# A change to a kernel

A Trainium2 kernel in Tile. Each change is traced through the code before it is run; then its result is given, and at the end why.

## The inputs

From the reference program:

~~~python
D_MODEL = 1024
BATCH = 1
SEQ = 1024
DEPTH = 1
N_MEM = 256
EPS = 1e-6
S5_WIDTH = D_MODEL // 2
S5_GROUP = 16
S5_GROUPS = S5_WIDTH // S5_GROUP
S5_STATE = 64
DT_MIN = 1e-3
DT_MAX = 1e-1
M_WIDTH = D_MODEL // 2
M_HEADS = 4
M_HEAD_DIM = M_WIDTH // M_HEADS
M_CONV = 4
M_CHUNK = 128
X_HEADS = 4
X_HEAD_DIM = D_MODEL // X_HEADS
D_FF = ((8 * D_MODEL // 3 + 255) // 256) * 256
FFN_CONV = 3
IN_WIDTHS = (S5_WIDTH, M_WIDTH, M_WIDTH, M_WIDTH, M_WIDTH, M_HEADS, M_HEADS, 2 * D_MODEL)
IN_WIDTH = sum(IN_WIDTHS)
kernel_name = "hybrid_s5_mlstm_gated_xattn_convffn"
~~~

The reference program's inputs, by name, type and shape:

~~~text
x: float32 [1, 1024, 1024]
mem: float32 [1, 256, 1024]
mix_norm_g: float32 [1, 1024]
w_in: float32 [1, 1024, 4616]
s5_lam_re: float32 [1, 32, 64]
s5_lam_im: float32 [1, 32, 64]
s5_b_re: float32 [1, 32, 64, 16]
s5_b_im: float32 [1, 32, 64, 16]
s5_c_re: float32 [1, 32, 16, 64]
s5_c_im: float32 [1, 32, 16, 64]
s5_d: float32 [1, 32, 16]
s5_log_dt: float32 [1, 32]
s5_w_glu: float32 [1, 512, 512]
s5_b_glu: float32 [1, 512]
m_conv_w: float32 [1, 4, 1024]
m_conv_b: float32 [1, 1024]
m_b_i: float32 [1, 4]
m_b_f: float32 [1, 4]
m_norm_g: float32 [1, 512]
w_br_s5: float32 [1, 512, 1024]
w_br_m: float32 [1, 512, 1024]
b_gate: float32 [1, 2048]
w_out: float32 [1, 1024, 1024]
x_norm_g: float32 [1, 1024]
mem_norm_g: float32 [1, 1024]
x_wq: float32 [1, 1024, 1024]
x_wkv: float32 [1, 1024, 2048]
x_wo: float32 [1, 1024, 1024]
f_norm_g: float32 [1, 1024]
f_w_up: float32 [1, 1024, 5632]
f_conv_w: float32 [1, 3, 5632]
f_conv_b: float32 [1, 5632]
f_w_down: float32 [1, 2816, 1024]
final_norm_g: float32 [1024]
~~~

## The kernel

This version passes the check below. Parts that the changes do not touch are left out, as marked.

~~~python
from contextlib import ExitStack
import functools
import math
import concourse.bass as bass
import concourse.tile as tile
from concourse import mybir
from concourse._compat import with_exitstack
from concourse.masks import make_identity
F32 = mybir.dt.float32
F32R = mybir.dt.float32r
I32 = mybir.dt.int32
AF = mybir.ActivationFunctionType
ALU = mybir.AluOpType
AX = mybir.AxisListType
PSUM = bass.MemoryType.PSUM
DRAM = bass.MemoryType.DRAM
P = 128
T = 1024
D = 1024
KD = D // P
NCH = T // P
EPS = 1e-6
MAGIC = 12582912.0
# ... lines 24 to 27 left out
DFF = 2816
NF = DFF // P
NH = 4
GROUPS = 32
CHG = 16
STATES = 64
BLK = 8
NBLK = T // BLK
PAIRS = GROUPS // 2
QP = 4
NS = 24
NV = 4
NR = 4
NZ = 6
NY = 18
NWARM = 8
ORDER = (
    "p0 r0 v0 p1 v1 g0 p2 r1 j0 m0 j1 m1 j2 m2 p3 s0 j3 m3 s1 s3 s2 y0 a0 a1 r2 a2 a3 r3 a4 y1 "
    "y2 y3 a5 a6 a7 "
).split()
QKV = (
    "k0 v0 q2 k1 v1 q3 k2 v2 k3 q4 v3 k4 v4 q5 k5 v5 v6 k6 v7 q6 k7 a0 a1 q7 "
).split()
COLS = {}
_at = 0
# ... lines 53 to 59 left out
NCOLS = _at
def _f32r(v):
    import numpy as np
    b = np.float32(v).view(np.uint32).astype(np.int64)
    b = (b + 0x800) & ~0xFFF
    return float(np.uint32(b).view(np.float32))
# ... lines 66 to 69 left out
def hybrid_layer(ctx: ExitStack, tc: tile.TileContext, a):
    nc = tc.nc
    cp = ctx.enter_context(tc.tile_pool(name="cp", bufs=1))
    sp = ctx.enter_context(tc.tile_pool(name="sp", bufs=1))
    wp = ctx.enter_context(tc.tile_pool(name="wp", bufs=2))
    sm = ctx.enter_context(tc.tile_pool(name="sm", bufs=1))
    pm = ctx.enter_context(tc.tile_pool(name="pm", bufs=1, space=PSUM))
    dr = ctx.enter_context(tc.tile_pool(name="dr", bufs=1, space=DRAM))
    seq = [0]
    def nm(s):
        seq[0] += 1
        return f"{s}_{seq[0]}"
    def S(dt=F32, shape=(P, T)):
        return sp.tile(list(shape), dt, tag="S", bufs=NS, name=nm("S"))
    def R(dt=F32):
        return sp.tile([P, T], dt, tag="R", bufs=NR, name=nm("R"))
    def Z(dt=F32):
        return sp.tile([P, T], dt, tag="Z", bufs=NZ, name=nm("Z"))
    def Y(dt=F32):
        return Yw(dt)[:, :512]
    def Yw(dt=F32):
        return sp.tile([P, 520], dt, tag="Y", bufs=NY, name=nm("Y"))
    def VV(dt=F32):
        return sp.tile([P, 1032], dt, tag="VV", bufs=NV, name=nm("VV"))
    def psM():
        return pm.tile([P, T], F32, tag="M", bufs=2, name=nm("M"))
    def psA():
        return pm.tile([P, 512], F32, tag="A", bufs=4, name=nm("A"))
    def small(shape, tag, bufs=1, dt=F32):
        return sm.tile(list(shape), dt, tag=tag, bufs=bufs, name=nm(tag))
    V, A, G, PE = nc.vector, nc.scalar, nc.gpsimd, nc.tensor
    cols = cp.tile([P, NCOLS], F32, name="cols")
    A.dma_start(out=cols[:, :KD], in_=a["cols"][:, :KD])
    A.dma_start(out=cols[:, KD:], in_=a["cols"][:, KD:])
    def col(name, i=0, n=1):
        o, _ = COLS[name]
        return cols[:, o + i : o + i + n]
    ident = cp.tile([P, P], F32, name="ident")
    make_identity(nc, ident)
    ones = cp.tile([P, 1], F32, name="ones")
    G.memset(ones, 1.0)
    mask = cp.tile([P, P], F32, name="mask")
# ... lines 112 to 114 left out
    ctab = cp.tile([P, NBLK], F32, name="ctab")
    G.iota(ctab, pattern=[[1, NBLK]], base=0, channel_multiplier=0,
           allow_small_or_imprecise_dtypes=True)
    delta = cp.tile([P, CHG], F32, name="delta")
    V.tensor_tensor(out=delta[0:32], in0=ident[0:32, 0:CHG], in1=ident[0:32, CHG : 2 * CHG], op=ALU.add)
    halfpi = cp.tile([P, 1], F32, name="halfpi")
    V.memset(halfpi, math.pi / 2)
    mhalf = cp.tile([P, 8], F32, name="mhalf")
    V.memset(mhalf, -0.5)
    warm = cp.tile([P, P], F32, name="warm")
# ... lines 125 to 128 left out
    class Halves:
        def __init__(self, tiles):
            self.tiles = tiles
        def __getitem__(self, key):
            w = key[1]
            i = w.start // 512
            return self.tiles[i][:, w.start - 512 * i : w.stop - 512 * i]
    def split(hi, lo, src, lo_eng=None):
        A.copy(out=hi, in_=src)
        (lo_eng or V).tensor_tensor(out=lo, in0=src, in1=hi.bitcast(F32), op=ALU.subtract)
    wcount = [0]
    low = [V, V]
    def load_w(src, shape, alloc=None):
        fw = shape[0] * shape[1]
        raw = wp.tile([P, T], F32, tag="WR", name=nm("WR"))[:, :fw]
        nc.sync.dma_start(out=raw.rearrange("p (k n) -> p k n", k=shape[0]), in_=src)
        if alloc is None:
            hi = wp.tile([P, T], F32R, tag="WH", name=nm("WH"))[:, :fw]
            lo = wp.tile([P, T], F32R, tag="WL", name=nm("WL"))[:, :fw]
        else:
            hi, lo = alloc(F32R)[:, :fw], alloc(F32R)[:, :fw]
        wcount[0] += 1
        split(hi, lo, raw, low[wcount[0] % 2])
        return (hi.rearrange("p (k n) -> p k n", k=shape[0]),
                lo.rearrange("p (k n) -> p k n", k=shape[0]))
    def gemm_part(ps, wk, xh, xl, width, first, last):
        wh, wl = wk
        spans = [(s, min(s + 512, width)) for s in range(0, width, 512)]
        for lhsT, rhs, is_first, is_last in ((wh, xh, True, False), (wh, xl, False, False), (wl, xh, False, True)):
            for s, e in spans:
                PE.matmul(ps[:, s:e], lhsT, rhs[:, s:e], start=first and is_first, stop=last and is_last)
    def ntile(src, xs, nk=KD, width=T):
        wh, wl = load_w(src, (nk, P))
        ps = psM()
        for k in range(nk):
            gemm_part(ps, (wh[:, k, :], wl[:, k, :]), xs[k][0], xs[k][1], width, k == 0, k == nk - 1)
        return ps
    def rstd_col(sq, n, out, more=(), alloc=None):
        ntt = out.shape[1]
        t = small([P, 8], "ms", 2)
        if more:
            pss = [psA() for _ in range(ntt)]
            for i, s_ in enumerate([sq[0], *more]):
                for j in range(ntt):
                    PE.matmul(pss[j][:, 0:1], s_[:, j * P : j * P + P], ones[:, 0:1], start=i == 0, stop=i == len(more))
            for j in range(ntt):
                V.tensor_scalar(out=t[:, j : j + 1], in0=pss[j][:, 0:1], scalar1=1.0 / n, scalar2=EPS, op0=ALU.mult, op1=ALU.add)
        else:
            ps = (alloc or psA)()
            for j in range(ntt):
                PE.matmul(ps[:, j : j + 1], sq[j // 4][:, (j % 4) * P : (j % 4) * P + P], ones[:, 0:1], start=True, stop=True)
            V.tensor_scalar(out=t[:, :ntt], in0=ps[:, :ntt], scalar1=1.0 / n, scalar2=EPS, op0=ALU.mult, op1=ALU.add)
        G.tensor_tensor(out=out, in0=t[:, :ntt], in1=mhalf[:, :ntt], op=ALU.pow)
    def bcast_col(cvec, halves):
        for i, ps in enumerate(halves):
            for j in range(4):
                PE.matmul(ps[:, j * P : (j + 1) * P], cvec[:, 4 * i + j : 4 * i + j + 1].broadcast_to([P, P]),
                          ident, start=True, stop=True)
    def rstd_bc(rcol, out):
        h = [psA(), psA()]
        bcast_col(rcol, h)
        for i in range(2):
            A.copy(out=out[:, 512 * i : 512 * i + 512], in_=h[i])
    def sq_acc(acc, x, first):
        if first:
            A.activation(out=acc, in_=x, func=AF.Square)
        else:
            t = Y()[:, : x.shape[1]]
            A.activation(out=t, in_=x, func=AF.Square)
            V.tensor_tensor(out=acc, in0=acc, in1=t, op=ALU.add)
    def scaled_split(x, g, hi, lo):
        A.activation(out=hi, in_=x, func=AF.Copy, scale=g)
        V.scalar_tensor_tensor(out=lo, in0=x, scalar=g, in1=hi.bitcast(F32), op0=ALU.mult, op1=ALU.subtract)
        return hi, lo
    v_tiles = [VV() for _ in range(4)]
    vt4 = [v.rearrange("p (c h d) -> p c h d", c=2, h=NH) for v in v_tiles]
    for v in vt4:
        G.memset(v[:, :, :, P : P + 1], 1.0)
    def vone(c, h):
        return vt4[c // 2][:, c % 2, h, :]
# ... lines 209 to 211 left out
    for k in range(KD):
        wh, wl = load_w(a["w_u"][k].unsqueeze(1), (1, 384))
        xr = R()
        xh, xl = S(F32R), S(F32R)
        hx.append((xh, xl))
        halves = [slice(0, 512), slice(512, T)]
        parts = [halves] if k else [[halves[0]], [halves[1]]]
        for p_ in parts:
            w = slice(p_[0].start, p_[-1].stop)
            nc.sync.dma_start(out=xr[:, w], in_=a["xT"][k][:, w])
            scaled_split(xr[:, w], col("mix_g", k), xh[:, w], xl[:, w])
        for i in range(2):
            sq_acc(sqs[i], xr[:, halves[i]], k == 0)
        for p_ in parts:
            for w_, x_, f, l in ((wh, xh, True, False), (wh, xl, False, False), (wl, xh, False, True)):
                for j in range(3):
                    for h in p_:
                        PE.matmul(pus[j][h.start // 512], w_[:, 0, j * P : (j + 1) * P], x_[:, h],
                                  start=k == 0 and f, stop=k == KD - 1 and l)
    r1 = cp.tile([P, 8], F32, name="r1")
    rb = R()
    Ud = dr.tile([GROUPS, CHG, BLK * NBLK], F32, name="Ud")
    Yd = dr.tile([4, P, T], F32, name="Yd")
    Kd = dr.tile([GROUPS, CHG, 7 * CHG + P], F32, name="Kd")
    for j in range(4):
        if j == 3:
            p3 = ntile(a["w_in"][0], hx)
            pus.append([p3[:, :512], p3[:, 512:]])
        u = R()
        uv = u.rearrange("p (s c) -> p c s", s=BLK)[:, :, ::-1]
        for i in range(2):
            uh = uv[:, 64 * i : 64 * i + 64]
            A.copy(out=uh, in_=pus[j][i].rearrange("p (c s) -> p c s", s=BLK))
            if j == 0 and i == 0:
                rstd_col(sqs, D, r1)
                rstd_bc(r1, rb)
# ... lines 248 to 267 left out
    def frac(dst, src, tmp):
        V.tensor_scalar(out=tmp, in0=src, scalar1=MAGIC, scalar2=-MAGIC, op0=ALU.add, op1=ALU.add)
        V.tensor_tensor(out=dst, in0=src, in1=tmp, op=ALU.subtract)
    def sincos(cos_out, sin_out, f, t1, t2):
        A.activation(out=t1, in_=f, func=AF.Sin, scale=math.pi)
        A.activation(out=t2, in_=f, func=AF.Abs)
        A.activation(out=t2, in_=t2, func=AF.Sin, scale=-math.pi, bias=halfpi)
        V.scalar_tensor_tensor(out=sin_out, in0=t1, scalar=2.0, in1=t2, op0=ALU.mult, op1=ALU.mult)
        V.tensor_tensor(out=t2, in0=t1, in1=t1, op=ALU.mult)
        V.tensor_scalar(out=cos_out, in0=t2, scalar1=-2.0, scalar2=1.0, op0=ALU.mult, op1=ALU.add)
    def cmul(e, re, im, ar, ai, br, bi, t1, t2):
        e.tensor_tensor(out=re, in0=ar, in1=br, op=ALU.mult)
        e.tensor_tensor(out=t1, in0=ai, in1=bi, op=ALU.mult)
        e.tensor_tensor(out=im, in0=ar, in1=bi, op=ALU.mult)
        e.tensor_tensor(out=t2, in0=ai, in1=br, op=ALU.mult)
        e.tensor_tensor(out=re, in0=re, in1=t1, op=ALU.subtract)
        e.tensor_tensor(out=im, in0=im, in1=t2, op=ALU.add)
    BC = S()
# ... lines 286 to 296 left out
    def tv(i, w=PAIRS):
        return tm[:, i * PAIRS : i * PAIRS + w]
# ... lines 299 to 315 left out
    for m in (1, BLK):
        fa, fb, fc, t_ = tv(3), tv(4), tv(5), tv(6)
        V.tensor_scalar_mul(fa, thf, TC1 * m)
        frac(fa, fa, t_)
        V.tensor_scalar_mul(fb, thf, TC2 * m)
        frac(fb, fb, t_)
        V.tensor_scalar_mul(fc, thl, TC1 * m)
        frac(fc, fc, t_)
        V.tensor_tensor(out=fb, in0=fb, in1=fc, op=ALU.add)
        V.scalar_tensor_tensor(out=fb, in0=thf, scalar=TC3 * m, in1=fb, op0=ALU.mult, op1=ALU.add)
        V.scalar_tensor_tensor(out=fb, in0=thl, scalar=TC2 * m, in1=fb, op0=ALU.mult, op1=ALU.add)
        if m == 1:
            V.tensor_tensor(out=f1, in0=fa, in1=fb, op=ALU.add)
            frac(f1, f1, t_)
        else:
            tr = small([P, PAIRS], "tr", 1, F32R)
# ... lines 332 to 372 left out
    def qv(t):
        return t.rearrange("p (q c) -> p q c", q=QP)
    def q4(t):
        return t.rearrange("p (q j h) -> p q j h", q=QP, j=BLK)
    def s5_params(qi):
        q0 = qi * QP
        def bco(x):
            return bcv[:, x, q0 : q0 + QP, :].unsqueeze(2).broadcast_to([P, QP, BLK, CHG])
        def pwo(x, j0):
            return pw[:, x, j0 : j0 + BLK, q0 : q0 + QP].rearrange("p j q -> p q j").unsqueeze(3).broadcast_to([P, QP, BLK, CHG])
        ab = [Y(), Y()]
        t_ = [Y(), Y()]
        hj = [t.rearrange("p (q h j) -> p q j h", q=QP, j=BLK) for t in (*ab, *t_)]
        cmul(V, hj[0], hj[1], bco(0), bco(1), pwo(0, 0), pwo(1, 0), hj[2], hj[3])
        abt = []
        for x in range(2):
            pt = psA()
            for q in range(QP):
                PE.transpose(pt[:, q * P : (q + 1) * P], qv(ab[x])[:, q], ident)
            t = Y()
            A.copy(out=t, in_=pt)
            abt.append(qv(t))
        ca = [Y(), Y()]
        t_ = [Y(), Y()]
        cmul(V, q4(ca[0]), q4(ca[1]), bco(2), bco(3), pwo(0, 1), pwo(2, 1), q4(t_[0]), q4(t_[1]))
        kk = Y()
        bd = kk[:, :256].rearrange("p (x q g h) -> p x q g h", x=2, q=QP, g=2)
        G.memset(kk[:, :256], 0.0)
        for x in range(2):
            for g in range(2):
                rows = slice(64 * g, 64 * g + 64)
                A.copy(out=bd[rows, x, :, g, :], in_=bcv[rows, x, q0 : q0 + QP, :])
        pk = psA()
# ... lines 406 to 420 left out
        for g in range(2):
            e = Y()
            for x in range(2):
                A.copy(out=e[64 * x : 64 * x + 64], in_=ca[x][64 * g : 64 * g + 64])
            es.append(qv(e))
        return abt, es
    def s5_run(qi, abt, es):
# ... lines 428 to 465 left out
        L = NBLK - 1
        sts = []
        for g in range(2):
            st = qv(Y())
            V.memset(st[:, :, 0:1], 0.0)
            rows = slice(64 * g, 64 * g + 64)
            V.tensor_tensor(out=st[0:64, :, 1:], in0=c1_[rows, :, :L], in1=c2_[rows, :, :L], op=ALU.subtract)
            V.tensor_tensor(out=st[64:128, :, 1:], in0=c3_[rows, :, :L], in1=c4_[rows, :, :L], op=ALU.add)
            sts.append(st)
        yt = [Y(), Y()]
        ytv = [t.rearrange("p (s q g h) -> p s q g h", s=4, q=QP, g=2) for t in yt]
# ... lines 477 to 487 left out
        for i in range(2):
            pt = psA()
            for s in range(4):
                PE.transpose(pt[:, s * P : (s + 1) * P], ytv[i][:, s].rearrange("p q g h -> p (q g h)"), ident)
            A.copy(out=yv[:, 4 * i : 4 * i + 4], in_=pt.rearrange("p (s c) -> p s c", s=4))
        nc.sync.dma_start(out=Yd[qi], in_=y)
    gate_if = small([P, 2, NH, NCH], "gate_if")
    KG = ((0, 3), (3, 6), (6, 8))
    def v_half(half):
        wv = []
        for k0, k1 in KG:
            n_ = (k1 - k0) * 260
            raw = wp.tile([P, T], F32, tag="WR", name=nm("WR"))[:, :n_]
            nc.sync.dma_start(out=raw.rearrange("p (k n) -> p k n", n=260), in_=a["w_v"][half, k0:k1].rearrange("k p n -> p k n"))
            hi, lo = S(F32R)[:, :n_], S(F32R)[:, :n_]
            split(hi, lo, raw)
            for k in range(k0, k1):
                wv.append((hi[:, (k - k0) * 260 : (k - k0 + 1) * 260], lo[:, (k - k0) * 260 : (k - k0 + 1) * 260]))
        for tt in range(NCH):
            ps = psM()[:, :260]
            tok = slice(tt * P, tt * P + P)
            for k in range(KD):
                wh, wl = wv[k]
# ... lines 511 to 513 left out
                PE.matmul(ps, xl, wh, start=False, stop=k == KD - 1)
            A.activation(out=vt4[tt // 2][:, tt % 2, 2 * half : 2 * half + 2, :P], in_=ps[:, :256].rearrange("p (h d) -> p h d", h=2),
                         func=AF.Copy, scale=r1[:, tt : tt + 1])
            A.activation(out=gate_if[:, half, :, tt], in_=ps[:, 256:260], func=AF.Copy, scale=r1[:, tt : tt + 1])
    gcol = small([P, 3, 32], "gcol")
    decay = small([P, 32], "decay")
    Rd = dr.tile([2, 32, P], F32, name="Rd")
    DSC = P ** -0.5
    def gate_rows():
        gr = S()
        def row(i):
            return gr[0:32, i * P : (i + 1) * P]
        pg = psA()
        for x in range(2):
            PE.transpose(pg[0:32, x * P : (x + 1) * P], gate_if[:, x].rearrange("p h c -> p (h c)"), ident)
        ig, xf, ls, bcum, aa_, cmax, Mx, tmpr = [row(i) for i in range(8)]
        bi, bf = col("b_i")[0:32], col("b_f")[0:32]
# ... lines 531 to 544 left out
        for i in range(2):
            PE.matmul(pg2[0:1, 32 * i : 32 * i + 32], gm[0:32, i : i + 1], ident[0:32, 0:32], start=True, stop=True)
        mr = S()[:, : 192].rearrange("p (x c) -> p x c", x=6)
        V.tensor_copy(out=mr[0:1, 0:2, :].rearrange("p x c -> p (x c)"), in_=pg2[0:1, 0:64])
        for h in range(NH):
            hs = slice(8 * h, 8 * h + 8)
            V.tensor_tensor_scan(out=mr[0:1, 2, hs], data0=mr[0:1, 0, hs], data1=mr[0:1, 1, hs], initial=0.0,
                                 op0=ALU.add, op1=ALU.max)
        V.memset(mr[0:1, 3, :], 0.0)
        mnv = mr[0:1, 2, :].rearrange("p (h c) -> p h c", h=NH)
        mpv = mr[0:1, 3, :].rearrange("p (h c) -> p h c", h=NH)
        V.tensor_copy(out=mpv[:, :, 1:], in_=mnv[:, :, : NCH - 1])
        V.tensor_tensor(out=mr[0:1, 4, :], in0=mr[0:1, 0, :], in1=mr[0:1, 3, :], op=ALU.add)
        V.tensor_tensor(out=mr[0:1, 4, :], in0=mr[0:1, 4, :], in1=mr[0:1, 2, :], op=ALU.subtract)
# ... lines 559 to 575 left out
        pg4 = psA()
        for i, r_ in enumerate((aa_, ls, ig)):
            PE.transpose(pg4[:, 32 * i : 32 * i + 32], r_, ident[0:32, 0:32])
        V.tensor_copy(out=gcol[:, 0:2].rearrange("p x c -> p (x c)"), in_=pg4[:, 0:64])
        V.tensor_scalar_mul(gcol[:, 2], pg4[:, 64:96], DSC)
    def proj_head(h):
        qk = []
        for i in range(2):
# ... lines 584 to 591 left out
            A.activation(out=acc, in_=acc, func=AF.Silu)
            qk.append(acc)
        ps = ntile(a["w_in"][9 + h], hx)
        so = S()
# ... lines 596 to 598 left out
    def mlstm_head(h, qt, kt, so):
        c8 = slice(8 * h, 8 * h + 8)
        dm, qw = [], []
        for i in range(2):
            d_, q_ = Y(), Y()
            dm.append(d_)
            qw.append(q_)
            c4 = slice(8 * h + 4 * i, 8 * h + 4 * i + 4)
            nc.sync.dma_start(out=d_, in_=Rd[0, c4].rearrange("c t -> (c t)").partition_broadcast(P))
            nc.sync.dma_start(out=q_, in_=Rd[1, c4].rearrange("c t -> (c t)").partition_broadcast(P))
# ... lines 609 to 614 left out
        for i in range(2):
            pt = psA()
            for c in range(4):
                PE.transpose(pt[:, c * P : (c + 1) * P], kt[:, (4 * i + c) * P : (4 * i + c + 1) * P], ident)
            V.tensor_tensor(out=qv(kw[i]), in0=qv(pt),
                            in1=gcol[:, 2, 8 * h + 4 * i : 8 * h + 4 * i + 4].unsqueeze(2).broadcast_to([P, 4, P]), op=ALU.mult)
        def ch(t, c):
            return t[c // 4][:, (c % 4) * P : (c % 4) * P + P]
        def cst(c):
            return Cs[c // 4][:, c % 4, :]
        for c0 in range(0, NCH - 1, 3):
            pc = psA()
            cr = range(c0, min(c0 + 3, NCH - 1))
            for c in cr:
                PE.matmul(pc[:, (c - c0) * 129 : (c - c0 + 1) * 129], ch(kw, c), vone(c, h), start=True, stop=True)
# ... lines 630 to 636 left out
        for i in range(2):
            pq = psA()
            for c in range(4 * i, 4 * i + 4):
                cs_ = slice(c * P, c * P + P)
                PE.matmul(pq[:, (c % 4) * P : (c % 4) * P + P], kt[:, cs_], qt[:, cs_], start=True, stop=True)
            V.scalar_tensor_tensor(out=dm[i], in0=pq, scalar=DSC, in1=dm[i], op0=ALU.mult, op1=ALU.mult)
        sot = [Y(), Y()]
        for i in range(2):
            pt = psA()
            for c in range(4):
                PE.transpose(pt[:, c * P : (c + 1) * P], so[:, (4 * i + c) * P : (4 * i + c + 1) * P], ident)
            A.copy(out=sot[i], in_=pt)
        dc = small([P, 4, NCH], "dc", 2)
        for c0 in range(0, NCH, 2):
            pq = psA()[:, :258].rearrange("p (c d) -> p c d", c=2)
            for c in (c0, c0 + 1):
# ... lines 653 to 669 left out
        for i in range(2):
            V.tensor_tensor(out=qv(sot[i]), in0=qv(sot[i]), in1=dc[:, 3, 4 * i : 4 * i + 4].unsqueeze(2).broadcast_to([P, 4, P]), op=ALU.mult)
            pt = psA()
            for c in range(4):
                PE.transpose(pt[:, c * P : (c + 1) * P], ch(sot, 4 * i + c), ident)
            A.activation(out=ymt[i], in_=pt, func=AF.Copy, scale=col("m_g", h))
        return ymt
    def gate_tile(i, n):
        ps = ntile(a["w_in"][13 + 8 * i + n], hx)
        gt = R()
        V.tensor_tensor(out=gt, in0=ps, in1=rb, op=ALU.mult)
        A.activation(out=gt, in_=gt, func=AF.Sigmoid, bias=col("b_gate", 8 * i + n))
        return gt
    merged, mgs = [], []
    def merge_tile(i, n, ys, gt=None):
        gt = gt or gate_tile(i, n)
        pb = ntile(a["w_br"][i, n], ys, nk=4)
        if i == 1:
            merged.append([Y(), Y()])
            for j in range(2):
                hs = slice(512 * j, 512 * j + 512)
                V.tensor_tensor(out=merged[n][j], in0=gt[:, hs], in1=pb[:, hs], op=ALU.mult)
            return
        hi, lo = S(F32R) if n < 4 else Z(F32R), Halves([Y(F32R), Y(F32R)])
        for j in range(2):
            hs = slice(512 * j, 512 * j + 512)
            m_ = merged[n][j]
            V.tensor_tensor(out=gt[:, hs], in0=gt[:, hs], in1=pb[:, hs], op=ALU.mult)
            V.tensor_tensor(out=m_, in0=m_, in1=gt[:, hs], op=ALU.add)
            split(hi[:, hs], lo[:, hs], m_)
        mgs.append((hi, lo))
    prm, hp, ym, ymf, ysp = {}, {}, {}, {}, {}
    def ym_split(h):
        hi, lo = S(F32R), S(F32R)
        for i in range(2):
            hs = slice(512 * i, 512 * i + 512)
            split(hi[:, hs], lo[:, hs], ymf[h][i])
        ym[h] = (hi, lo)
    def y_load(j):
        y = Z()
        nc.sync.dma_start(out=y, in_=Yd[j])
        A.activation(out=y, in_=y, func=AF.Gelu_apprx_tanh)
        hi, lo = (VV(F32R)[:, :T], VV(F32R)[:, :T]) if j < 2 else (S(F32R), S(F32R))
        split(hi, lo, y)
        ysp[j] = (hi, lo, y)
    for step in ORDER:
# ... lines 716 to 737 left out
    for j in range(4):
        ps = ntile(a["w_glu"][j], ysp, nk=4)
        hi, lo = (S(F32R), S(F32R)) if j < 2 else (VV(F32R)[:, :T], VV(F32R)[:, :T])
        for i in range(2):
            hs = slice(512 * i, 512 * i + 512)
            A.activation(out=ps[:, hs], in_=ps[:, hs], func=AF.Sigmoid, bias=col("b_glu", j))
            y_ = ysp[j][2][:, hs]
            V.tensor_tensor(out=y_, in0=y_, in1=ps[:, hs], op=ALU.mult)
            split(hi[:, hs], lo[:, hs], y_)
        y2.append((hi, lo))
    early.append(gate_tile(0, 1))
    for n in range(KD):
        merge_tile(0, n, y2, early[n] if n < 2 else None)
    X1d = dr.tile([KD, P, T], F32, name="X1d")
    def resid(ws, xs, x_of, g_name, alloc):
# ... lines 753 to 755 left out
        for n in range(KD):
# ... lines 757 to 759 left out
            for j in range(2):
                hs = slice(512 * j, 512 * j + 512)
                xj = xt[:, hs]
                V.tensor_tensor(out=xj, in0=xj, in1=ps[:, hs], op=ALU.add)
# ... lines 764 to 770 left out
            A.dma_start(out=X1d[n], in_=xt)
            xg_.append((hi, lo))
        return xg_, sq
    def x_load(n):
        t = S()
        A.dma_start(out=t, in_=a["xT"][n])
        return t
    x1g, sq1 = resid(a["w_out"], mgs, x_load, "x_g",
                     lambda n: (VV(F32R)[:, :T], VV(F32R)[:, :T]) if n < 2 else (S(F32R), S(F32R)))
    NM = 256
    mhv = []
    mzt = Z()
    msq = [mzt[:, :512]]
    mt_ = mzt[:, 512:]
    for i in range(2):
        mr_ = Z()
        A.dma_start(out=mr_.rearrange("p (k m) -> p k m", k=4), in_=a["memT"][i])
        mh_, ml_ = S(F32R), S(F32R)
        for k4 in range(4):
            w = slice(k4 * NM, (k4 + 1) * NM)
            scaled_split(mr_[:, w], col("mem_g", 4 * i + k4), mh_[:, w], ml_[:, w])
            if i == 0 and k4 == 0:
                A.activation(out=msq[0][:, :NM], in_=mr_[:, w], func=AF.Square)
            else:
                A.activation(out=mt_[:, :NM], in_=mr_[:, w], func=AF.Square)
                V.tensor_tensor(out=msq[0][:, :NM], in0=msq[0][:, :NM], in1=mt_[:, :NM], op=ALU.add)
            mhv.append((mh_[:, w], ml_[:, w]))
    rm = cp.tile([P, 2], F32, name="rm")
    r2 = cp.tile([P, 8], F32, name="r2")
    rmb = cp.tile([P, NM], F32, name="rmb")
    Kt = [(R(F32R), Z(F32R)), (R(F32R), Z(F32R))]
    kv_k = [[t[:, (n % 4) * NM : (n % 4) * NM + NM] for t in Kt[n // 4]] for n in range(KD)]
    qx = []
    def q_tile(n):
        ps = ntile(a["w_q"][n], x1g)
        q0 = S(F32R)
        q_ = [(q0[:, :512], q0[:, 512:]), (Y(F32R), Y(F32R))]
        for j in range(2):
            split(*q_[j], ps[:, 512 * j : 512 * j + 512])
        qx.append(q_)
    def k_tile(n):
        ps = ntile(a["w_k"][n], mhv, width=NM)
        kf = Y()[:, :NM]
        V.tensor_tensor(out=kf, in0=ps[:, :NM], in1=rmb, op=ALU.mult)
        split(*kv_k[n], kf)
    def v_step(pv, k):
        wh, wl = load_w(a["w_vv"][k].unsqueeze(1), (1, D))
        for m in range(2):
            ms = slice(m * P, m * P + P)
            mh_, ml_ = mhv[k][0][:, ms], mhv[k][1][:, ms]
            for lhsT, rhs, f, l in ((mh_, wh, True, False), (mh_, wl, False, False), (ml_, wh, False, True)):
                for j in range(2):
                    PE.matmul(pv[2 * m + j], lhsT, rhs[:, 0, 512 * j : 512 * j + 512], start=k == 0 and f, stop=k == KD - 1 and l)
    low[:] = [V, V]
    q_tile(0)
    q_tile(1)
    rstd_col(msq, D, rm)
    rstd_col(sq1, D, r2)
    pmb = psA()
    for j in range(2):
        PE.matmul(pmb[:, j * P : (j + 1) * P], rm[:, j : j + 1].broadcast_to([P, P]), ident, start=True, stop=True)
    A.copy(out=rmb, in_=pmb[:, :NM])
    r2s = cp.tile([P, 8], F32, name="r2s")
    V.tensor_scalar_mul(r2s, r2, 256.0 ** -0.5)
    r2n = cp.tile([P, 8], F32, name="r2n")
    V.tensor_scalar_mul(r2n, r2, -(256.0 ** -0.5))
    pes = {}
    def att_probs(t0, h):
        ps = psA()
        for i in range(2):
            tok = slice((t0 + i) % 4 * P, ((t0 + i) % 4 + 1) * P)
            for d in range(2):
                (qh, ql), (kh, kl) = qx[2 * h + d][t0 // 4], kv_k[2 * h + d]
                for lhsT, rhs, f, l in ((qh, kh, d == 0, False), (qh, kl, False, False), (ql, kh, False, d == 1)):
                    PE.matmul(ps[:, i * NM : (i + 1) * NM], lhsT[:, tok], rhs, start=f, stop=l)
        mx = small([P, 4, 2], "mx", 3)
        V.reduce_max(out=mx[:, 0], in_=ps.rearrange("p (i m) -> p i m", i=2), axis=AX.X)
        V.tensor_tensor(out=mx[:, 1], in0=mx[:, 0], in1=r2n[:, t0 : t0 + 2], op=ALU.mult)
        pe = wp.tile([P, T], F32, tag="WR", name=nm("WR"))[:, :512] if h % 2 and (t0 or h > 2) else Y()
        for i in range(2):
            A.activation(out=pe[:, i * NM : (i + 1) * NM], in_=ps[:, i * NM : (i + 1) * NM], func=AF.Exp,
                         scale=r2s[:, t0 + i : t0 + i + 1], bias=mx[:, 1, i : i + 1], accum_out=mx[:, 2, i : i + 1])
        V.reciprocal(out=mx[:, 3], in_=mx[:, 2])
        pev = pe.rearrange("p (i m) -> p i m", i=2)
        V.tensor_tensor(out=pev, in0=pev, in1=mx[:, 3].unsqueeze(2).broadcast_to([P, 2, NM]), op=ALU.mult)
        return pe
    pv = [psA() for _ in range(4)]
    for step in QKV:
        n = int(step[1])
        if step[0] == "k":
            k_tile(n)
        elif step[0] == "q":
            q_tile(n)
        elif step[0] == "a":
            pes[n] = att_probs(0, n)
        else:
            v_step(pv, n)
        if step == "v7":
            Vt = [(R(F32R), R(F32R)), (Z(F32R), Z(F32R))]
            for m in range(2):
                for j in range(2):
                    js = slice(512 * j, 512 * j + 512)
                    scaled_split(pv[2 * m + j], rm[:, m : m + 1], Vt[m][0][:, js], Vt[m][1][:, js])
    oT = [(S(F32R), S(F32R)) for n in range(KD)]
    def att_turn(pe):
        pt = psA()
        for m in range(2):
            for i in range(2):
                PE.transpose(pt[:, (2 * m + i) * P : (2 * m + i + 1) * P], pe[:, i * NM + m * P : i * NM + (m + 1) * P], ident)
        pT = VV(F32R)
        ph, pl = pT[:, :512], pT[:, 512:1024]
        split(ph, pl, pt)
        return ph, pl
    def att_values(t0, h, ph, pl):
        w = slice(t0 * P, (t0 + 2) * P)
        po = psA()
        for d in range(2):
            o = po[:, d * NM : (d + 1) * NM]
            ns = slice((2 * h + d) * P, (2 * h + d + 1) * P)
            for m in range(2):
                ms = slice(m * NM, (m + 1) * NM)
                for lhsT, rhs, f, l in ((Vt[m][0], ph, m == 0, False), (Vt[m][0], pl, False, False), (Vt[m][1], ph, False, m == 1)):
                    PE.matmul(o, lhsT[:, ns], rhs[:, ms], start=f, stop=l)
            split(oT[2 * h + d][0][:, w], oT[2 * h + d][1][:, w], o)
    X2d = dr.tile([KD, P, T], F32, name="X2d")
    Gd = dr.tile([NF, P, T], F32, name="Gd")
    Cd = dr.tile([4, P, T], F32, name="Cd")
    H = H0, H1 = slice(0, 512), slice(512, T)
    r3 = cp.tile([P, 8], F32, name="r3")
    x2sq = Z()
    low[:] = [V, V]
    ow, x1 = [], []
    def x1_load(n):
        if n < KD:
            t = S()
            nc.sync.dma_start(out=t, in_=X1d[n])
            x1.append(t)
    def o_load(n):
        ow.append(load_w(a["w_o"][n % KD], (KD, P)))
    def o_tile(half, n):
        hs = H[half]
        wh, wl = ow.pop(0)
        ps = psA() if half else psM()[:, H0]
        for k in range(KD):
            gemm_part(ps, (wh[:, k, :], wl[:, k, :]), oT[k][0][:, hs], oT[k][1][:, hs], 512, k == 0, k == KD - 1)
        xj = x1[n][:, hs]
        V.tensor_tensor(out=xj, in0=xj, in1=ps, op=ALU.add)
        if n == 0:
            A.activation(out=x2sq[:, hs], in_=xj, func=AF.Square)
        else:
            t = Z()[:, H0]
            A.activation(out=t, in_=xj, func=AF.Square)
            V.tensor_tensor(out=x2sq[:, hs], in0=x2sq[:, hs], in1=t, op=ALU.add)
        A.dma_start(out=X2d[n][:, hs], in_=xj)
    def o_norm(half):
        rc = r3[:, 4 * half : 4 * half + 4]
        rstd_col([x2sq[:, H[half]]], D, rc, alloc=psM)
        pb = psM()[:, H0]
        bcast_col(rc, [pb])
        return pb
    def normed(n, half, pb):
        xj = x1[n][:, H[half]]
        V.scalar_tensor_tensor(out=xj, in0=xj, scalar=col("f_g", n), in1=pb, op0=ALU.mult, op1=ALU.mult)
        return xj
    X = {p: [None] * 4 for p in range(1, 8)}
    def put(p, i, f, alloc):
        t = alloc(F32R)
        X[p][i] = hi, lo = t[:, H0], t[:, H1]
        split(hi, lo, f)
    NE, HOLD = 8, 4
    wslot = [6]
    class Pair:
        BANK = {1: 0, 2: 0, 6: 1, 7: 2, 4: 2, 5: 3, 3: 3}
        FRESH = (1, 5, 6, 7)
        def __init__(self, f):
            self.f, self.w, self.banks, self.src, self.n = f, {}, {}, {}, 0
            self.ra = self.rb = None
        def load(self, both):
            r0 = wp.tile([P, T], F32, tag="WR", name=nm("WR"))
            nc.sync.dma_start(out=r0, in_=a["w_up"][self.f, :, :T])
            a11, a12 = r0[:, H0], r0[:, H1]
            self.src = {1: a11, 2: a12}
            if not both:
                return
            if HOLD <= self.f < NE:
                self.ra = Z()
                nc.sync.dma_start(out=self.ra, in_=Cd[self.f - HOLD])
            if self.f < NE:
                a21, a22 = Y(), Y()
                for i, t in enumerate((a21, a22)):
                    nc.sync.dma_start(out=t, in_=a["w_up"][self.f, :, T + 512 * i : T + 512 * i + 512])
            else:
                r1 = S()
                nc.sync.dma_start(out=r1, in_=a["w_up"][self.f, :, T:])
                a21, a22 = r1[:, H0], r1[:, H1]
            s1, s2, s3, s4 = [Y() for _ in range(4)]
            V.tensor_tensor(out=s1, in0=a21, in1=a22, op=ALU.add)
            V.tensor_tensor(out=s2, in0=s1, in1=a11, op=ALU.subtract)
            V.tensor_tensor(out=s3, in0=a11, in1=a21, op=ALU.subtract)
            V.tensor_tensor(out=s4, in0=a12, in1=s2, op=ALU.subtract)
            self.src = {1: a11, 2: a12, 3: s4, 4: a22, 5: s1, 6: s2, 7: s3}
        def weights(self, p):
            k = wslot[0] = (wslot[0] + 1) % 7
            if k in (1, 3, 5):
                hi, lo = Y(F32R), Y(F32R)
            else:
                w = wp.tile([P, T], F32R, tag="WH" if k in (0, 4) else "WL", name=nm("W2"))
                hi, lo = w[:, H0], w[:, H1]
            split(hi, lo, self.src[p])
            self.w[p] = (hi, lo)
        def bank(self, i):
            if i not in self.banks:
                if i in (1, 2):
                    m = psM()
                    self.banks[1], self.banks[2] = m[:, H0], m[:, H1]
                else:
                    self.banks[i] = psA()
            return self.banks[i]
        def product(self, p):
            ps = self.bank(self.BANK[p])
            wh, wl = self.w.pop(p)
            for i in range(4):
                c = slice(i * P, (i + 1) * P)
                xh, xl = X[p][i]
                for lhsT, rhs, f, l in ((wh, xh, p in self.FRESH and i == 0, False), (wh, xl, False, False), (wl, xh, False, i == 3)):
                    PE.matmul(ps, lhsT[:, c], rhs, start=f, stop=l, skip_group_check=True)
            if p == 1:
                self.ra = Z()
            elif p == 7:
                self.rb = S() if self.f < NE else Z()
            ra, rb = self.ra, self.rb
            if p == 1:
                A.copy(out=ra[:, H1], in_=ps)
            elif p == 2:
                A.copy(out=ra[:, H0], in_=ps)
                if HOLD <= self.f < NE:
                    A.dma_start(out=Cd[self.f - HOLD], in_=ra)
            elif p == 7:
                V.tensor_tensor(out=rb[:, H0], in0=ra[:, H1], in1=ps, op=ALU.add)
            else:
                out, in0 = {6: (ra[:, H1], ra[:, H1]), 5: (rb and rb[:, H1], rb and rb[:, H0]), 4: (rb and rb[:, H0], ra[:, H1]),
                            3: (ra[:, H1], ra[:, H1])}[p]
                V.tensor_tensor(out=out, in0=in0, in1=ps, op=ALU.add)
        def conv(self, raw, ct):
            acc = S()
            A.activation(out=acc, in_=raw, func=AF.Identity, scale=col("fcw", 3 * ct + 2), bias=col("fcb", ct))
            for d_ in range(1, 3):
                V.scalar_tensor_tensor(out=acc[:, d_:], in0=raw[:, : T - d_], scalar=col("fcw", 3 * ct + 2 - d_),
                                       in1=acc[:, d_:], op0=ALU.mult, op1=ALU.add)
            return acc
        def finish(self):
            ga = self.conv(self.ra, self.f)
            A.activation(out=ga, in_=ga, func=AF.Gelu_apprx_tanh)
            gb = self.conv(self.rb, NF + self.f)
            V.tensor_tensor(out=gb, in0=ga, in1=gb, op=ALU.mult)
            nc.sync.dma_start(out=Gd[self.f], in_=gb)
    FCH = 2
    def hidden(fs, alloc):
        gs = []
        for f in fs:
            g = alloc()
            nc.sync.dma_start(out=g, in_=Gd[f])
            hi, lo = S(F32R), S(F32R)
            split(hi, lo, g)
            gs.append((hi, lo))
        return gs
    def load_down(fs, alloc):
        return [load_w(a["w_down"][f].unsqueeze(1), (1, T), alloc) for f in fs]
    chunks = [list(range(f, f + FCH)) for f in range(0, NF - 2 * FCH, FCH)]
    pairs = [Pair(f) for f in range(NF)]
    jobs = [(f + i, p) for f in range(0, NE, 2) for p in (1, 2) for i in range(2)]
    jobs += [(f, p) for f in range(NF) for p in ((1, 6, 7, 5, 2, 4, 3) if f >= NE else (6, 7, 5, 4, 3))]
    def weights(k):
        if k < len(jobs):
            f, p = jobs[k]
            if p not in pairs[f].src:
                pairs[f].load(k >= 2 * NE)
            pairs[f].weights(p)
    units = [(t0, h) for t0 in range(0, NCH, 2) for h in range(4)]
    turned = None
    for u in range(len(units)):
        t_ = att_turn(pes.pop(u))
        if u + 2 < len(units):
            pes[u + 2] = att_probs(*units[u + 2])
        if u:
            att_values(*units[u - 1], *turned)
        turned = t_
        if u == 6:
            o_load(0)
            x1_load(0)
            x1_load(1)
        if u >= 8:
            o_load(u - 7)
            x1_load(u - 6)
            o_tile(0, u - 8)
    att_values(*units[-1], *turned)
    for n in range(KD):
        if n < KD - 1:
            o_load(n + 1)
        o_tile(1, n)
        if n == 1:
            pb = o_norm(0)
        if 1 <= n < 7:
            for m in ((), (0,), (1, 2), (3, 4), (5,), (6,), (7,))[n]:
                put(1 + m % 2, m // 2, normed(m, 0, pb), R if m % 2 else VV)
        if n == KD - 2:
            for k in range(3):
                weights(k)
    for k in range(3, 7):
        weights(k)
    pb = o_norm(1)
    def up_job(k):
        f, p = jobs[k]
        pr = pairs[f]
        if k >= 2 * NE:
            if pr.n == 3 and f:
                pairs[f - 1].finish()
            pr.n += 1
        pr.product(p)
    for k in range(2 * NE):
        up_job(k)
        if k + 7 < 2 * NE:
            weights(k + 7)
    t2s = []
    for i in range(4):
        xe, xo = x1[2 * i], x1[2 * i + 1]
        b12, b22 = normed(2 * i, 1, pb), normed(2 * i + 1, 1, pb)
        V.tensor_tensor(out=xe[:, H0], in0=b12, in1=xe[:, H0], op=ALU.subtract)
        t2 = Y()
        V.tensor_tensor(out=t2, in0=b22, in1=xe[:, H0], op=ALU.subtract)
        put(6, i, t2, S)
        t2s.append(t2)
    for k in range(2 * NE, 2 * NE + 2):
        weights(k)
    for i in range(4):
        xe, xo = x1[2 * i], x1[2 * i + 1]
        V.tensor_tensor(out=xe[:, H1], in0=xo[:, H1], in1=xe[:, H1], op=ALU.subtract)
        put(7, i, xe[:, H1], S)
    for i in range(4):
        put(5, i, x1[2 * i][:, H0], S)
    for k in range(2 * NE + 2, 2 * NE + 7):
        weights(k)
    for i in range(4):
        xo = x1[2 * i + 1]
        V.tensor_tensor(out=xo[:, H0], in0=xo[:, H0], in1=t2s[i], op=ALU.subtract)
        put(4, i, xo[:, H0], S)
    for i in range(4):
        put(3, i, x1[2 * i + 1][:, H1], S)
    for k in range(2 * NE, len(jobs)):
        if jobs[k] == (NF - 1, 1):
            nxt = hidden(chunks[0], S), load_down(chunks[0], None)
            x2 = [VV()[:, :T] if n < 4 else R() for n in range(KD)]
            for n in range(KD):
                nc.sync.dma_start(out=x2[n], in_=X2d[n])
        up_job(k)
        weights(k + 7)
    def downs(ws, gs):
        for n in range(KD):
            if n % 2:
                ps = [psA(), psA()]
            else:
                m = psM()
                ps = [m[:, H0], m[:, H1]]
            cs_ = slice(n * P, (n + 1) * P)
            for i, ((wh, wl), (gh, gl)) in enumerate(zip(ws, gs)):
                for lhsT, rhs, f, l in ((wh, gh, i == 0, False), (wh, gl, False, False), (wl, gh, False, i == len(ws) - 1)):
                    for h, w in ((0, H0), (1, H1)):
                        PE.matmul(ps[h], lhsT[:, 0, cs_], rhs[:, w], start=f, stop=l)
            for h, w in ((0, H0), (1, H1)):
                V.tensor_tensor(out=x2[n][:, w], in0=x2[n][:, w], in1=ps[h], op=ALU.add)
    last = list(range(NF - 2 * FCH, NF))
    for c, fs in enumerate(chunks):
        gs, ws = nxt
        if c + 1 < len(chunks):
            nxt = hidden(chunks[c + 1], Z), load_down(chunks[c + 1], S if c % 2 == 0 else None)
        else:
# ... lines 1147 to 1152 left out
    r4 = cp.tile([P, 8], F32, name="r4")
    def down_part(ps, n, w, fs, first, last):
        cs_ = slice(n * P, (n + 1) * P)
        for i in fs:
            gemm_part(ps, (ws[i][0][:, 0, cs_], ws[i][1][:, 0, cs_]), gs[i][0][:, w], gs[i][1][:, w], w.stop - w.start,
                      first and i == fs[0], last and i == fs[-1])
    def span_sum(si, t0, t1, between):
        w, nt = slice(t0, t1), t1 - t0
        sq, more = Z(), []
        pss = {}
# ... lines 1163 to 1171 left out
        for n in range(KD):
            if n == 4 and between is not None:
                between()
            if si == 0:
# ... lines 1176 to 1184 left out
            else:
                t = Y()[:, :nt]
                A.activation(out=t, in_=xh_, func=AF.Square)
                if si == 2 and n > 4:
                    more.append(t)
                else:
                    (G if si < 1 else V).tensor_tensor(out=sq[:, :nt], in0=sq[:, :nt], in1=t, op=ALU.add)
        return sq, more
    def span_norm(on_pool, t0, t1, sq, more):
        w, nt = slice(t0, t1), t1 - t0
        rc = r4[:, t0 // P : t1 // P]
        rstd_col([sq], D, rc, more)
        pb = psA()
        for j in range(nt // P):
            PE.matmul(pb[:, j * P : (j + 1) * P], rc[:, j : j + 1].broadcast_to([P, P]), ident, start=True, stop=True)
        rs = Y()[:, :nt]
        A.copy(out=rs, in_=pb[:, :nt])
# ... lines 1202 to 1211 left out
    ONP = ((1, 2, 4, 5, 7), (1, 4, 6), (1, 4, 7))
    norm = None
    for si, sp_ in enumerate(((0, 512), (512, 768), (768, 1024))):
        sums = span_sum(si, *sp_, norm)
        norm = functools.partial(span_norm, ONP[si], *sp_, *sums)
# ... lines 1217 to 1219 left out
    def c(v):
        return np.ascontiguousarray(v)
    def chan(v):
        return np.asarray(v).reshape(-1, P).T
    w_in = np.asarray(inp["w_in"])[0]
    def ntiles(w):
        k, n = w.shape
        return c(w.reshape(k // P, P, n // P, P).transpose(2, 1, 0, 3))
# ... lines 1228 to 1246 left out
    def pairs(v):
        v = np.asarray(v)[0]
        return v.reshape(PAIRS, 2, STATES, *v.shape[2:]).transpose(1, 2, 0, *range(3, v.ndim + 1)).reshape(P, -1)
# ... lines 1250 to 1268 left out
def build(shapes):
    import concourse.bacc as bacc
    nc = bacc.Bacc("TRN2", target_bir_lowering=False, num_devices=1, dynamic_dma_scratch_size=2048)
    a = {}
    for n, s in shapes.items():
        a[n] = nc.dram_tensor(f"in_{n}_dram", s, F32, kind="ExternalInput").ap()
    a["out"] = nc.dram_tensor("out_0_dram", (KD, P, T), F32, kind="ExternalOutput").ap()
    with tile.TileContext(nc, schedule_with_timeline_sim=True) as tc:
        hybrid_layer(tc, a)
    return nc
def kernel(**inputs):
    import numpy as np
    from concourse.bass_utils import run_bass_kernel_spmd
    o = _layout(inputs)
    nc = build({n: v.shape for n, v in o.items()})
    r = run_bass_kernel_spmd(nc, [{f"in_{n}_dram": v for n, v in o.items()}], core_ids=[0])
    out = r.results[0]["out_0_dram"]
    return np.ascontiguousarray(out.reshape(D, T).T).reshape(1, T, D)
~~~

## The check

Each version is built for the chip and then run in the instruction-level simulator with its race detector on. The run must end, and the outputs must be finite and agree with the reference within bounds. A version can fail by a data race, a semaphore race, a deadlock, NaN or inf, wrong values, a read of memory that it has not written, or a refusal by the build. The simulator fills memory that was never written with NaN and refuses most reads of bytes that still belong to an earlier tile. Tile gives a tile its slot at its first write; tiles of one tag take their slots in the order in which the code first writes them, while other ready work may be reordered; a deadlock over slots is found when the kernel is built.

## Change 1, to the kernel above

~~~diff
--- before.py
+++ after.py
@@ -846,7 +846,7 @@
         mx = small([P, 4, 2], "mx", 3)
         V.reduce_max(out=mx[:, 0], in_=ps.rearrange("p (i m) -> p i m", i=2), axis=AX.X)
         V.tensor_tensor(out=mx[:, 1], in0=mx[:, 0], in1=r2n[:, t0 : t0 + 2], op=ALU.mult)
-        pe = wp.tile([P, T], F32, tag="WR", name=nm("WR"))[:, :512] if h % 2 and (t0 or h > 2) else Y()
+        pe = wp.tile([P, T], F32, tag="WR", name=nm("WR"))[:, :512] if h % 2 and t0 < 4 else Y()
         for i in range(2):
             A.activation(out=pe[:, i * NM : (i + 1) * NM], in_=ps[:, i * NM : (i + 1) * NM], func=AF.Exp,
                          scale=r2s[:, t0 + i : t0 + i + 1], bias=mx[:, 1, i : i + 1], accum_out=mx[:, 2, i : i + 1])
@@ -862,7 +862,7 @@
         elif step[0] == "q":
             q_tile(n)
         elif step[0] == "a":
-            pes[n] = att_probs(0, n)
+            pes.setdefault(0, []).append(att_probs(2 * n, 0))
         else:
             v_step(pv, n)
         if step == "v7":
@@ -873,25 +873,24 @@
                     scaled_split(pv[2 * m + j], rm[:, m : m + 1], Vt[m][0][:, js], Vt[m][1][:, js])
     oT = [(S(F32R), S(F32R)) for n in range(KD)]
     def att_turn(pe):
-        pt = psA()
+        out = []
         for m in range(2):
-            for i in range(2):
-                PE.transpose(pt[:, (2 * m + i) * P : (2 * m + i + 1) * P], pe[:, i * NM + m * P : i * NM + (m + 1) * P], ident)
-        pT = VV(F32R)
-        ph, pl = pT[:, :512], pT[:, 512:1024]
-        split(ph, pl, pt)
-        return ph, pl
-    def att_values(t0, h, ph, pl):
-        w = slice(t0 * P, (t0 + 2) * P)
-        po = psA()
-        for d in range(2):
-            o = po[:, d * NM : (d + 1) * NM]
-            ns = slice((2 * h + d) * P, (2 * h + d + 1) * P)
-            for m in range(2):
-                ms = slice(m * NM, (m + 1) * NM)
+            pt = psA()
+            for i in range(4):
+                PE.transpose(pt[:, i * P : (i + 1) * P], pe[i // 2][:, i % 2 * NM + m * P : i % 2 * NM + (m + 1) * P], ident)
+            pT = VV(F32R)
+            split(pT[:, :512], pT[:, 512:1024], pt)
+            out.append((pT[:, :512], pT[:, 512:1024]))
+        return out
+    def att_values(half, h, probs):
+        w = slice(512 * half, 512 * half + 512)
+        for n in (2 * h, 2 * h + 1):
+            po = psA()
+            ns = slice(n * P, (n + 1) * P)
+            for m, (ph, pl) in enumerate(probs):
                 for lhsT, rhs, f, l in ((Vt[m][0], ph, m == 0, False), (Vt[m][0], pl, False, False), (Vt[m][1], ph, False, m == 1)):
-                    PE.matmul(o, lhsT[:, ns], rhs[:, ms], start=f, stop=l)
-            split(oT[2 * h + d][0][:, w], oT[2 * h + d][1][:, w], o)
+                    PE.matmul(po, lhsT[:, ns], rhs, start=f, stop=l)
+            split(oT[n][0][:, w], oT[n][1][:, w], po)
     X2d = dr.tile([KD, P, T], F32, name="X2d")
     Gd = dr.tile([NF, P, T], F32, name="Gd")
     Cd = dr.tile([4, P, T], F32, name="Cd")
@@ -1046,24 +1045,31 @@
             if p not in pairs[f].src:
                 pairs[f].load(k >= 2 * NE)
             pairs[f].weights(p)
-    units = [(t0, h) for t0 in range(0, NCH, 2) for h in range(4)]
+    units = [(half, h) for half in range(2) for h in range(4)]
+    def probs(u, i):
+        if u < len(units):
+            pes.setdefault(u, []).append(att_probs(4 * units[u][0] + 2 * i, units[u][1]))
+    def first_half(n):
+        if n >= 0:
+            o_load(n + 1)
+            x1_load(n + 2)
+            o_tile(0, n)
     turned = None
     for u in range(len(units)):
-        t_ = att_turn(pes.pop(u))
-        if u + 2 < len(units):
-            pes[u + 2] = att_probs(*units[u + 2])
-        if u:
-            att_values(*units[u - 1], *turned)
-        turned = t_
-        if u == 6:
+        if u == 4:
             o_load(0)
             x1_load(0)
             x1_load(1)
-        if u >= 8:
-            o_load(u - 7)
-            x1_load(u - 6)
-            o_tile(0, u - 8)
-    att_values(*units[-1], *turned)
+        probs(u + 1, 0)
+        t_ = att_turn(pes.pop(u))
+        first_half(2 * (u - 5) + 1)
+        probs(u + 1, 1)
+        if u:
+            att_values(*units[u - 1], turned)
+        turned = t_
+        first_half(2 * (u - 4))
+    first_half(KD - 1)
+    att_values(*units[-1], turned)
     for n in range(KD):
         if n < KD - 1:
             o_load(n + 1)
~~~

### Trace

1. The diff, hunk by hunk.
 - `pe` in `att_probs`: the condition for a "WR" tile (bufs=2) becomes `h % 2 and t0 < 4`; otherwise a "Y" tile (NY=18).
 - QKV steps a0, a1: now `att_probs(0, 0)` and `att_probs(2, 0)`, appended to the list `pes[0]`.
 - `att_turn`: takes two `pe` tiles, makes two psA banks and two "VV" tiles (NV=4), one per memory half m.
 - `att_values`: takes a half and a head; one psA bank [128, 512] per n, writing 512 columns of `oT[n]`.
 - `units`: 8 pairs (half, h). `probs` and `first_half` are new; the o_load, x1_load and o_tile calls move.

2. "Y" tiles come first. `q_tile` gives each n one S tile for half 0 and `(Y(F32R), Y(F32R))` for half 1, so eight calls hold 16 Y tiles, and they are read only by `att_probs` with `t0 // 4 == 1`. Do the new `pe` tiles fit in the other two?
 - QKV end: q0..q6 hold 14 and a0, a1 add 2, making 16; q7 adds 2, making 18. `kf` of k7 ended at its split. Exactly full.
 - u=0: `probs(1, 0)` is t0=0, h=1, a WR tile. Turn 0 ends two Y. `probs(1, 1)` is t0=2, h=1, WR. Y live: 16.
 - u=1: unit 2 has h=2, so Y twice: 18.
 - u=2: `probs(3, 0)` is WR, turn 2 ends two Y, `probs(3, 1)` is WR: 16.
 - u=3: unit 4 is (1, 0), with t0=4 and 6: Y twice. These are also the last reads of `qx[0][1]` and `qx[1][1]`, ending 4 Y.
 - u=4: 12 of qx plus 2 of unit 4 is 14; `probs(5, 0)` makes 15, before the turn. Each later unit ends four more.
 The peak is 18, equal to NY.

3. "WR", two slots. Before u=0 the last WR tile is q7's raw, ended by its split. Unit 1 takes both slots (from `probs(1, 0)` and `probs(1, 1)`), held until turn 1. Does any `load_w` come between? u=0 and u=1 call `first_half` with -9, -8, -7 and -6, and `if n >= 0` stops them. Unit 3 takes both at u=2, and turn 3 at u=3 ends them; `first_half` gets at most -2 there. `o_load(0)` is at u=4, after turn 3 in code. From unit 4 on t0 is at least 4, so no `pe` uses WR. That suspicion ends at `t0 < 4`.

4. "VV", four slots. `x1g` keeps four of them (n < 2) until q_tile(7), which is issued before any turn. Turn 0 takes 2 and turn 1 takes 2, making 4; `att_values(*units[0], turned)` then ends two. At u=2, turn 2 needs two with only unit 1's two alive. A middle trip, u=5: unit 4's two are alive, unit 5's two make four, and values(4) ends unit 4's. At the end, values(7) is written before the puts into VV, whose first is at n=2 of the second loop. It fits without a spare.

5. "S", 24 slots, with the x1 loads now earlier. Unit 0's probabilities end two of the eight `q0` tiles, and units 1, 2 and 3 end two each by u=2. oT gains four at each values call: 4 at u=1 (with 2 q0 left), 8 at u=2, 12 at u=3. At the start of u=4, x1_load(0) and (1) make 14; values(3) makes 18; x1_load(2..7) make 24. `x1_load` does nothing for n=8. Creation of oT by the list takes no slot; its first writes are by unit, and x1[0], x1[1] being written before oT[6], oT[7] costs nothing. At q7 itself x1g's 12 and q's 8 make 20, unchanged in count.

6. "Z", six slots: Kt's lo tiles 2, Vt[1] 2, `x2sq` 1, and `t` in `o_tile` 1, which is six. The old order also ran o_tile(0, ·) while Kt and Vt were alive, and the sum fits on its own.

7. WH and WL, two each. o_load(0) at u=4; `first_half(0)` loads 1, then o_tile(0, 0) pops 0. Every trip holds at most two pairs. `first_half(7)` loads n=8, `a["w_o"][8 % KD]`, that is w_o[0], for o_tile(1, 0).

8. Are all o_tile(0, n) called once and in order? u=4: -1, then 0. u=5: 1, 2. u=6: 3, 4. u=7: 5, 6. Afterwards `first_half(KD - 1)` gives 7. x1[n] is loaded before use: n=0 and 1 at u=4, then n+2 each time. Tile 0 needs every oT[k] in columns 0..511. Units 0..3 cover h=0..3, and values(3) stands in u=4 ahead of `first_half(0)`. values(7) stands ahead of the second loop, so columns 512..1023 are complete for o_tile(1, ·).

9. Could slot waits form a cycle across tags? Each tag is handed out in code order, and steps 2 to 7 show that, at each first write, the earlier code alone leaves a slot free. The earliest unfinished instruction can therefore always go on. The "mx" tiles (3 slots) live only inside one `att_probs`.

10. Indices. In `att_turn`, `i % 2 * NM` is (i % 2)·256. i=0: pe[0] columns m·128 onward; i=1: pe[0] from 256 + m·128; i=2, 3: pe[1] likewise. The largest end is 256+128+128 = 512, the width of `pe`. pe[0] is t0=4·half and pe[1] is t0+2, since a0 comes before a1 and `probs(·, 0)` before `probs(·, 1)`. Output column i·128 is thus token tile 4·half+i, with memory m·128.. on partitions. q at t0=6 uses tok columns 256..511 of half 1. q7 is the last QKV step, so qx[2..7] exist for units 1 to 3.

11. `att_values`: for n = 2h and 2h+1, six matmuls go to one `po` of 512 fp32, exactly one 2 KiB bank. The flags are start on m=0's first and stop on m=1's last, with nothing else in that bank. The Trainium skill's PSUM page limits one matmul output to one bank and has `first_mm` clear the whole bank's bits on the quadrants that the matmul writes; each group here owns its bank. The sum over m and hi/lo terms is the same product as before. `split` writes columns `w` of 512 tokens from [128, 512]; shapes agree, and V has only one PSUM input.

12. PSUM slots. psA has four. pv's four end at `scaled_split` after v7, before a0. The rest each hold a bank briefly: one per att_probs, one per m in the turn, one per n in values. o_tile(0) uses psM. ScalarE and VectorE reads of one bank in `split` are serialized by Tile.

13. Names: `probs` is a parameter inside `att_values` and a function outside; the local one shadows only there. `turned` is passed whole, and the u=0 None is guarded by `if u`. No left-out part (mlstm_head, resid and the others) changes; resid's unseen Z or Y temporaries precede the altered code.

14. Weighing. No fault was found. The riskiest access is the pair of Y tiles for unit 2 at u=1, taking Y to 18 of 18; it is closed by `h % 2 and t0 < 4`, which puts unit 1 in WR. Next is VV at four of four, closed by values(u-1) being written before turn(u+1). The forecast is that the version builds, runs to the end and agrees.

Verdict before the run: it passes the check (chance of passing: 91 in 100).

### Result

The version passed the check. It also gave the right result on a Trainium2 chip.

## Why change 1 passed

A near version read memory that it had not written, or went out of bounds:

~~~text
RuntimeError: Attempt to read data for sbuf tensor S_943_6606 (id: 757) accessed memory that's potentially conflicting with
  - S_768_5456 (line 83, id: 603)
~~~

From that version to this one:

~~~diff
--- before.py
+++ after.py
@@ -1063,10 +1063,11 @@
         probs(u + 1, 0)
         t_ = att_turn(pes.pop(u))
-        first_half(2 * (u - 4))
+        first_half(2 * (u - 5) + 1)
         probs(u + 1, 1)
         if u:
             att_values(*units[u - 1], turned)
         turned = t_
-        first_half(2 * (u - 4) + 1 if u >= 4 else -1)
+        first_half(2 * (u - 4))
+    first_half(KD - 1)
     att_values(*units[-1], turned)
     for n in range(KD):
~~~

The easiest place to break is the first call of `o_tile(0, 0)`. Its `gemm_part` loop runs `k` over all eight `oT[k]` in columns 0..511. `oT[6]` and `oT[7]` get those columns from `att_values` for unit 3, `(0, 3)`, which runs at u=4 as `att_values(*units[u - 1], turned)`. In the passing version the call between turn and probabilities is `first_half(2 * (u - 5) + 1)`, which is -1 at u=4 and stopped by `if n >= 0`. `first_half(2 * (u - 4))` reaches 0 only after `att_values`. All later half-0 tiles follow it, and `first_half(KD - 1)` supplies tile 7.

The near version had `first_half(2 * (u - 4))` in the earlier place. At u=4 it ran `o_tile(0, 0)` before unit 3's values, so it read `oT[6]` and `oT[7]` before their first write. The message reports a read of `S_943_6606` in memory conflicting with `S_768_5456`. Likely `S_943_6606` is one of those four `oT` tiles, for the message does not name the Python variable. The rule comes from the code and the stated check: a tile gets its slot at its first write, and most reads of bytes of an earlier tile through a tile not yet written, these matmul reads among them, are refused.

The trace in hindsight. The forecast was right. Step 8 decided it: "values(3) stands in u=4 ahead of `first_half(0)`", which is exactly the order that the near version lacked. Step 4 is false in "whose first is at n=2 of the second loop": the tuple entry for n=1 is `(0,)`, and m=0 takes VV, so the first VV put is at n=1. The loop still follows values(7), so the conclusion holds. Step 5 is false in "At q7 itself x1g's 12 and q's 8 make 20, unchanged in count": the new a0 and a1 are all of unit 0's half-0 probabilities and come before q7, so two `q0` tiles have ended and the count is 12 + 6 = 18, two fewer than before the change; it still fits in 24. Step 14 put the tightest risk in Y at 18 of 18; that count is right, but the near failure came from the order in step 8. Step 13's remark on `resid` temporaries rested on left-out lines. The pass settles the slot doubts of steps 2 to 7 for this build.

To carry over. When a software-pipelined loop moves a consumer that reads every tile of a set, find the trip in which the last of the columns that it reads are written, and check that the consumer's first call stands after that write, in the same trip or a later one.
